# A change to a kernel

A Trainium2 kernel in raw Bass. Each change is traced through the code before it is run; then its result is given, and at the end why.

## The inputs

From the reference program:

~~~python
D_MODEL = 1024
BATCH = 1
SEQ = 1024
DEPTH = 2
DEC_BATCH = 1
DEC_SEQ = 32
PAST_LEN = 1024
CHUNK = 64
QBLOCK = 128
D_MIX = D_MODEL
M_HEADS = 8
M_DK = 64
M_DV = 64
M_WIDTH = M_HEADS * M_DV
A_HEADS = 8
NOPE_DIM = 64
ROPE_DIM = 32
V_DIM = 64
A_WIDTH = A_HEADS * V_DIM
Q_RANK = 256
KV_RANK = 256
ROPE_THETA = 10000.0
D_FF = -(-8 * D_MODEL // (3 * 256)) * 256
RMS_EPS = 1e-6
F_BIAS_INIT = 3.0
ATTN_SCALE = (NOPE_DIM + ROPE_DIM) ** -0.5
IN_SIZES = (M_HEADS * M_DK, M_HEADS * M_DK, M_WIDTH, M_WIDTH, 2 * M_HEADS, Q_RANK, KV_RANK, ROPE_DIM)
D_IN = 2 * M_HEADS * M_DK + 2 * M_WIDTH + 2 * M_HEADS + Q_RANK + KV_RANK + ROPE_DIM
kernel_name = "hymba_mlstm_mla_streaming_step"
_drawn_inputs = setup_inputs
def setup_inputs(seed: int = 0) -> dict:
    key = jax.random.key(seed)
    ks = jax.random.split(key, 24)
    f32 = jnp.float32
    def nrm(k, shape, scale):
        return jax.random.normal(k, shape, f32) * scale
    def gain(k, shape):
        return 1.0 + 0.05 * jax.random.normal(k, shape, f32)
    b_gates = jnp.concatenate([nrm(ks[8], (DEPTH, M_HEADS), 0.1),
                               F_BIAS_INIT + nrm(ks[9], (DEPTH, M_HEADS), 0.5)], axis=-1)
    return {
        "x_prompt": nrm(ks[0], (BATCH, SEQ, D_MODEL), 1.0),
        "x_sample": nrm(ks[1], (DEC_BATCH, DEC_SEQ, D_MODEL), 1.0),
        "cache_ckv": nrm(ks[2], (DEPTH, DEC_BATCH, PAST_LEN, KV_RANK), 1.0),
        "cache_krope": nrm(ks[3], (DEPTH, DEC_BATCH, PAST_LEN, ROPE_DIM), 1.0),
        "state_mlstm_C": nrm(ks[4], (DEPTH, DEC_BATCH, M_HEADS, M_DK, M_DV), 0.5),
        "state_mlstm_n": nrm(ks[5], (DEPTH, DEC_BATCH, M_HEADS, M_DK), 0.5),
        "state_mlstm_m": nrm(ks[6], (DEPTH, DEC_BATCH, M_HEADS), 1.0),
        "g_pre_mix": gain(ks[10], (DEPTH, D_MODEL)),
        "g_post_mix": gain(ks[11], (DEPTH, D_MODEL)),
        "g_pre_ffn": gain(ks[12], (DEPTH, D_MODEL)),
        "g_post_ffn": gain(ks[13], (DEPTH, D_MODEL)),
        "w_in": nrm(ks[7], (DEPTH, D_MODEL, D_IN), D_MODEL ** -0.5),
        "b_gates": b_gates,
        "g_mlstm_head": gain(ks[14], (DEPTH, M_WIDTH)),
        "g_q_norm": gain(ks[15], (DEPTH, Q_RANK)),
        "w_uq": nrm(ks[16], (DEPTH, Q_RANK, A_HEADS * (NOPE_DIM + ROPE_DIM)), Q_RANK ** -0.5),
        "g_kv_norm": gain(ks[17], (DEPTH, KV_RANK)),
        "w_ukv": nrm(ks[18], (DEPTH, KV_RANK, A_HEADS * (NOPE_DIM + V_DIM)), KV_RANK ** -0.5),
        "w_out": nrm(ks[19], (DEPTH, D_MIX, D_MODEL), D_MIX ** -0.5),
        "w_ffn_in": nrm(ks[20], (DEPTH, D_MODEL, 2 * D_FF), D_MODEL ** -0.5),
        "w_ffn_out": nrm(ks[21], (DEPTH, D_FF, D_MODEL), D_FF ** -0.5),
    }
def setup_inputs(seed=0):
    import zlib
    import numpy as np
    out = dict(_drawn_inputs(seed))
    spreads = {}
    factors = {'g_q_norm': 4.183}
    for name, (base, spread) in spreads.items():
        noise = np.random.default_rng([zlib.crc32(name.encode()), seed]).standard_normal(out[name].shape)
        drawn = base * np.exp(spread * noise) if base else spread * noise
        out[name] = jnp.asarray(drawn.astype(out[name].dtype))
    for name, factor in factors.items():
        out[name] = (out[name] * factor).astype(out[name].dtype)
    return out
~~~

## The kernel

This version passes the check below. Parts that the changes do not touch are left out, as marked.

~~~python
from contextlib import ExitStack
import concourse.bass as bass
from concourse import mybir
F32 = mybir.dt.float32
F32R = mybir.dt.float32r
ALU = mybir.AluOpType
ACT = mybir.ActivationFunctionType
AX = mybir.AxisListType.X
P = 128
D = 1024
KT = D // P
SEQ, DEC, PAST = 1024, 32, 1024
T = SEQ + DEC
NG = 3
TG = T // NG
LAYERS = 2
HEADS, HD = 8, 64
PAIRS = HEADS // 2
ROPE = 32
RANK = 256
# ... lines 21 to 26 left out
KEYS = T + PAST
HB = HD + 1
SLAB = 1024
BANK = 512
# ... lines 31 to 41 left out
SET_PAIRS, SET_OUT, SET_FFN = 1, (21, 0), (25, 4)
SET_USES = (91, 70)
TILES = 161
TILE_PAIRS, TILE_LATENT, TILE_OUT, TILE_FFN = 1, 17, 21, 29
NORMS = 6
# ... lines 47 to 51 left out
BLOCKS = [(_kt, _kt * P, 512) for _kt in range(4)] + [(_kt, max(512, _kt * P), SEQ) for _kt in range(8)]
# ... lines 53 to 55 left out
def encoder_step(nc, a, o):
    with ExitStack() as ctx:
        base = -(-nc.sbuf_base // 32) * 32
        room = (nc.sbuf_usable_end - base) // 32 * 32
        ctx.enter_context(nc.sbuf_tensor("arena", [P, room // 4], F32))
        place = [0]
        def home(name, col, cols, dt=F32, rows=P):
            return nc.alloc_sbuf_tensor_at(name, [rows, cols], dt, offset=base + 4 * col)
# ... lines 64 to 68 left out
        def sem(name):
            return ctx.enter_context(nc.semaphore(name))
        X = sb("residual", KT * T)
        Y = sb("branch", KT * T)
        STAGE = place[0]
# ... lines 74 to 77 left out
        W2 = sb("work", 2 * T)
        SS = sb("sum_squares", T)
        RS = sb("rstd", T)
        N4COL = place[0]
        N4 = sb("gates_by_token", CH * 32)
        UCOL = place[0]
        UROW = sb("b_minus_m", TP, rows=8)
        TRIG = home("trig", UCOL, T)[64:128, :]
        IDN = sb("identity", P)
        ONES = sb("ones", P)
# ... lines 88 to 96 left out
        SMALL = sb("small", 64)
# ... lines 98 to 100 left out
        PS = ctx.enter_context(nc.psum_tensor("acc", [P, 8 * BANK], F32))
        x_spill = nc.dram_tensor("x_spill", [P, KT * T], F32, kind="Internal").ap()
        def bank(b, w, rows=(0, P), off=0):
            return PS[rows[0]:rows[1], b * BANK + off:b * BANK + off + w]
        def pset(s, rows=(0, P)):
            return PS[rows[0]:rows[1], 3 * s * BANK:3 * (s + 1) * BANK].rearrange("p (n c) -> p n c", n=3)[:, :, 0:TG]
        def by(ap, n):
            return ap.rearrange("p (n c) -> p n c", n=n)
# ... lines 109 to 112 left out
        def xt(k):
            return X[:, k * T:(k + 1) * T]
        def yt(k):
            return Y[:, k * T:(k + 1) * T]
        QT, KTT, VT, OM = X[:, 0:TP], X[:, TP:2 * TP], X[:, 2 * TP:3 * TP], X[:, 3 * TP:3 * TP + T]
        KW = X[:, 4 * TP:5 * TP]
        VX = X[:, 5 * TP:5 * TP + CH * 2 * HB]
        C0 = 5 * TP + CH * 2 * HB
        CS = X[:, C0:C0 + 11 * 2 * HB]
        def cs(c, rows=(0, P), cols=(0, 2 * HB)):
            return X[rows[0]:rows[1], C0 + c * 2 * HB + cols[0]:C0 + c * 2 * HB + cols[1]]
        def gt(i, c0=0, c1=TP):
            return Y[0:8, i * TP + c0:i * TP + c1]
        G4 = 5 * TP
        QTS = (QT, Y[:, 4 * T:4 * T + TP])
        KTS = (KTT, Y[:, 4 * T + TP:4 * T + 2 * TP])
# ... lines 129 to 136 stand in the diff
        CQH, CQL = home("cq_hi", STAGE, 2 * T, F32R), home("cq_lo", STAGE + 2 * T, 2 * T, F32R)
        CKH, CKL = home("ckv_hi", STAGE + 4 * T, 2 * T, F32R), home("ckv_lo", STAGE + 6 * T, 2 * T, F32R)
        HEAD0, HEAD1 = STAGE + 8 * T, STAGE + 8 * T + 4 * SEQ
        QH = [home(f"q_hi{i}", c, SEQ, F32R) for i, c in enumerate((HEAD0, HEAD1))]
        QL = [home(f"q_lo{i}", c + SEQ, SEQ, F32R) for i, c in enumerate((HEAD0, HEAD1))]
        KH = [home(f"k_hi{i}", c + 2 * SEQ, SEQ, F32R) for i, c in enumerate((HEAD0, HEAD1))]
# ... lines 143 to 152 stand in the diff
        PTT = Y[:, 4 * T:4 * T + 2048]
        QS, PT9 = home("sample_q", N4COL, 256), home("sample_p_new", N4COL, 256)
        KRF = Y[64:96, 6 * T:6 * T + KEYS]
        KRRAW = 7 * T
        VN = X[:, 0:8 * 768]
        QF = X[0:96, 6144:6144 + SEQ]
        KF = X[0:64, 7168:7168 + SEQ], W2[0:64, T:T + SEQ]
        WUKT = W2[0:64, 0:2048]
        PR = [SS[:, 0:BANK], SS[:, BANK:2 * BANK], RS[:, 0:BANK], RS[:, BANK:2 * BANK]]
# ... lines 162 to 164 left out
        raw_free = [sem("raw_free0"), sem("raw_free1")]
        slab_ready = [sem(f"slab_ready{i}") for i in range(3)]
        slab_free = [sem(f"slab_free{i}") for i in range(3)]
        tile_done = sem("tile_done")
        emptied = [sem("set_emptied0"), sem("set_emptied1")]
# ... lines 170 to 176 stand in the diff
        gate_exps, gate_turned, gates_ready = sem("gate_exps"), sem("gate_turned"), sem("gates_ready")
        m_stored = sem("m_stored")
        mixer_cleared = sem("mixer_cleared")
        state_loaded, state_stored, states_ready = sem("state_loaded"), sem("state_stored"), sem("states_ready")
        chain_done, vx_tail, kv_turned, vx_ready, kw_ready, upd_ready = sem("chain_done"), sem("vx_tail"), sem("kv_turned"), sem("vx_ready"), sem("kw_ready"), sem("upd_ready")
        u_split, u_ready, pt_ready = sem("u_split"), sem("u_ready"), sem("pt_ready")
# ... lines 183 to 185 left out
        cache_loaded, rows_known = sem("cache_loaded"), sem("rows_known")
        lat_scaled, lat_hi, lat_ready = sem("lat_scaled"), sem("lat_hi"), sem("lat_ready")
        cache_turned, cache_taken, new_taken = sem("cache_turned"), sem("cache_taken"), sem("new_taken")
        kr_mul, kr_turned, kr_full = sem("kr_mul"), sem("kr_turned"), sem("kr_full")
# ... lines 190 to 213 left out
        def _(sp):
# ... lines 215 to 225 left out
            for l in range(LAYERS):
                one = bass.ds(l, 1)
                sp.wait_ge(raw_free[0], l * RAW_USES[0] + 1)
                g = RAW[:, 0:SLAB].rearrange("p (k c) -> p k c", k=KT)
                for dst, src, n in ((0, COL_G, 8), (32, COL_G + 8, 8), (64, COL_KR, 32), (96, COL_KR + 16, 16), (112, COL_KR, 16)):
                    sp.dma_start(g[:, :, dst:dst + n], w_in[one, :, :, src:src + n].rearrange("l p k c -> (l p) k c")).then_inc(gate_raw_landed, 16)
# ... lines 232 to 246 left out
                for p in range(PAIRS - 1):
                    for i in range(3):
                        pair_slab(p + 1, i)
                    sp.wait_ge(chain_done, l * PAIRS + p + 1)
# ... lines 251 to 254 left out
                sp.wait_ge(chain_done, (l + 1) * PAIRS)
                latent_slab(3)
                store_states(PAIRS - 1)
                for k in range(2):
                    sp.wait_ge(raw_free[k], l * RAW_USES[k] + RAW_UQ[k] + 1)
                    hs = RAW[:, k * SLAB:(k + 1) * SLAB].rearrange("p (h c) -> p h c", h=HEADS)
                    for dst, src, n in ((0, 0, 96), (96, 80, 16), (112, 64, 16)):
                        sp.dma_start(hs[:, :, dst:dst + n], w_uq[one, :, k, :, src:src + n].rearrange("l p h c -> (l p) h c")).then_inc(uq_landed[k], 16)
# ... lines 263 to 287 left out
        def _(pool):
# ... lines 289 to 291 left out
            def split(l, slot, use, landed, count, to=None, to_use=None):
# ... lines 293 to 297 left out
                pool.tensor_tensor(hi, raw, ONES[:, 0:1].broadcast_to([P, SLAB]), ALU.mult)
# ... lines 299 to 305 left out
                    pool.wait_ge(hi_ready, (l * 2 + i) * KT + k + 1)
                    pool.tensor_tensor(HL[:, k * T:(k + 1) * T], yt(k), HH[:, k * T:(k + 1) * T], ALU.subtract).then_inc(h_ready_pool, 1)
            with pool.Fori(0, LAYERS) as l:
                split(l, 0, 0, gate_raw_landed, (l + 1) * 16 * 5)
                before_norm(l, 0)
# ... lines 311 to 324 stand in the diff
                    for e in range(2):
                        raw = RAW[:, k * SLAB:(k + 1) * SLAB].rearrange("p (h s c) -> p s h c", s=2, h=HEADS)[:, e]
                        hi, lo = wide(WKH[:, k * SLAB:(k + 1) * SLAB])[:, e], wide(WKL[:, k * SLAB:(k + 1) * SLAB])[:, e]
                        pool.tensor_tensor(hi, raw, ONES[:, 0:1].unsqueeze(2).broadcast_to([P, HEADS, HD]), ALU.mult)
                        pool.drain()
# ... lines 330 to 332 left out
                places = IDN[96:112, 96:104].unsqueeze(2).broadcast_to([16, 8, 64])
                column = lambda c: RC[96:112, c:c + 1].unsqueeze(2).broadcast_to([16, 8, 64])
                def constant_rows(i):
                    pool.tensor_tensor(chunk(KH[i], 0), column(0), column(0), ALU.mult)
                    pool.tensor_tensor(chunk(KH[i], 1), places, column(0), ALU.add)
# ... lines 338 to 340 left out
                    pool.tensor_tensor(chunk(QH[i], 0), places, column(1), ALU.mult)
                    pool.tensor_tensor(chunk(QH[i], 1), column(2), column(2), ALU.mult)
# ... lines 343 to 346 left out
                    pool.tensor_tensor(KL[i][64:96], KRF[:, 0:SEQ], KH[i][64:96], ALU.subtract)
# ... lines 348 to 360 left out
                pool.wait_ge(lat_ready, l * 4 + 4)
                pool.wait_ge(new_taken, l + 1)
                one32 = ONES[:, 0:1].unsqueeze(2).broadcast_to([P, 32, HD])
                pool.tensor_tensor(VN.rearrange("p (j c) -> p j c", c=192)[:, :, 64:128], one32, one32, ALU.mult).then_inc(v_ones, 1)
# ... lines 365 to 386 left out
        def _(pe):
# ... lines 388 to 393 left out
            def wait_set(l, s, use):
                pe.wait_ge(emptied[s], l * SET_USES[s] + use + 1)
# ... lines 396 to 423 left out
            def mean_square(l, i, summed, count, total=SS):
                pe.wait_ge(summed, count)
                for n in range(NG):
                    mm = pe.matmul(bank(n, TG), ONES[:, :], total[:, n * TG:(n + 1) * TG], start=True, stop=True)
                mm.then_inc(ms_ready, 1)
            def sum_squares(l, i):
                for k in range(KT):
# ... lines 431 to 434 left out
                    mm.then_inc(sq_added if k < KT - 1 else ms_ready, 1)
# ... lines 436 to 446 left out
            with pe.Fori(0, LAYERS) as l:
                sum_squares(l, 0)
                mm = product(l, 0, 0, 0, 0, ready=h_tile(l, 0))
                mm.then_inc(tile_done, 1)
                pe.drain().then_inc(slab_free[0], 1)
                def fill(p, a, b):
                    for t in range(a, b):
# ... lines 454 to 456 left out
                        if k == KT - 1:
                            mm.then_inc(tile_done, 1)
                def mlstm(p, par):
# ... lines 460 to 467 left out
                    pe.transpose(bank(7, P, off=P), KTS[par][:, last], IDN[:, :]).then_inc(kv_turned, 1)
# ... lines 469 to 487 left out
                    pe.wait_ge(u_split, l + 1)
                    pe.wait_ge(states_ready, u + 1)
                    u_rows(0)
                    for g in range(3):
# ... lines 492 to 519 left out
                        for c in range(CG):
                            mm = pe.transpose(bank(6, P, off=c * P), HBUF[:, c * P:(c + 1) * P], IDN[:, :])
# ... lines 522 to 526 left out
                for c in range(CH):
                    mm = pe.transpose(PS[:, 3 * BANK + c * P:3 * BANK + (c + 1) * P], X[:, G4 + c * P:G4 + (c + 1) * P], IDN[:, :])
                for j in range(PAIRS):
                    mm = pe.matmul(bank(6, CH, off=j * CH), SEL[:, j * P:(j + 1) * P], SMALL[0:8, 40:40 + CH], start=True, stop=True)
                mm.then_inc(gate_turned, 1)
                fill(0, 2 * KT, 4 * KT)
                pe.drain().then_inc(slab_free[1], 1)
                pe.wait_ge(gates_ready, l + 1)
                mlstm(0, 0)
                mlstm(1, 1)
# ... lines 537 to 552 stand in the diff
                    h, k = j // 2, j % 2
                    out, src = PS[0:64, 3 * BANK + j * P:3 * BANK + (j + 1) * P], RAW[:, k * SLAB + h * P:k * SLAB + h * P + 64]
                    if j == 0:
                        pe.matmul(out, src, IDN[:, :], start=True, stop=True)
# ... lines 557 to 566 stand in the diff
                            w, x = slice(k * SLAB + h * P, k * SLAB + (h + 1) * P), slice(k * T + n * BANK, k * T + (n + 1) * BANK)
                            mm = three(bank(n, BANK), SH[:, w], SL[:, w], CQH[:, x], CQL[:, x], k == 0, k == 1)
                    mm.then_inc(q_proj, 1)
                    if h == HEADS - 1:
                        pe.drain().then_inc(slab_free[0], 1)
                        pe.drain().then_inc(slab_free[1], 1)
                def k_pair(p):
                    for n in range(2):
                        for k in range(2):
                            w, x = slice(k * SLAB + p * P, k * SLAB + (p + 1) * P), slice(k * T + n * BANK, k * T + (n + 1) * BANK)
                            mm = three(bank(n, BANK), WKH[:, w], WKL[:, w], CKH[:, x], CKL[:, x], k == 0, k == 1)
# ... lines 578 to 580 left out
                    for j in range(j0, j1):
                        i, k0, k1 = MAX_BLOCKS[j]
                        if j >= len(banks):
                            pe.wait_ge(smax_taken, hd * NM + j - len(banks) + 1)
                        pe.matmul(bank(banks[j % len(banks)], k1 - k0), QH[i2][0:MROWS, i * P:(i + 1) * P], KH[i2][0:MROWS, k0:k1], start=True, stop=True)                          .then_inc(smax_ready, 1)
# ... lines 586 to 592 stand in the diff
                q_head(0)
                for h in range(HEADS):
                    for k in range(2):
                        w, x = slice(k * SLAB + h * P, k * SLAB + (h + 1) * P), slice(k * T + SEQ, k * T + T)
                        mm = three(bank(2, DEC, off=h * DEC), SH[:, w], SL[:, w], CQH[:, x], CQL[:, x], k == 0, k == 1)
# ... lines 598 to 600 left out
                for c in range(CH):
                    w = P if c < CH - 1 else DEC
# ... lines 603 to 605 left out
                    for j in range(2):
                        pe.transpose(bank(b, P, (0, w), j * P), X[:, (2 + j) * T + c * P:(2 + j) * T + c * P + w], IDN[:, :])
                    pe.transpose(bank(b, ROPE, (0, w), 2 * P), KRF[:, c * P:c * P + w], IDN[64:96, 64:96]).then_inc(nat_turned, 1)
                pe.wait_ge(sq_nope, l + 1)
                for h in range(HEADS):
                    for k in range(2):
                        mm = pe.matmul(bank(7, DEC, off=k * 256 + h * DEC), WUKT[:, (2 * h + k) * P:(2 * h + k + 1) * P],
                                       QS[0:64, h * DEC:(h + 1) * DEC], start=True, stop=True)
                mm.then_inc(absorbed, 1)
                pe.wait_ge(lat_ready, l * 4 + 4)
                pe.wait_ge(wkv_ready, (l + 1) * 2)
                for kt in range(8):
                    b = 3 + kt % 4
                    if kt >= 4:
                        pe.wait_ge((v_even, v_odd)[kt % 2], l * 4 + (kt - 4) // 2 + 1)
                    else:
                        pe.wait_ge(nat_staged, l * CH + (9 if kt == 0 else kt + 5))
# ... lines 623 to 650 left out
                for e in range(2):
# ... lines 652 to 656 left out
                    pe.transpose(PS[0:DEC, at + SEQ:at + SEQ + P], src[:, 0:DEC], IDN[:, :]).then_inc(ss_turned, 1)
# ... lines 658 to 677 left out
                def scores(h, b):
                    hd, i2 = l * HEADS + h, h % 2
                    kt, q0, q1 = BLOCKS[b]
# ... lines 681 to 688 left out
                def mixed(h, b):
                    hd = l * HEADS + h
                    kt, q0, q1 = BLOCKS[b]
# ... lines 692 to 700 left out
                    pe.matmul(PS[:, 6 * BANK + q0:6 * BANK + q1], VN[:, v:v + P], PR[b % 4][:, 0:q1 - q0], start=kt == 0,
                              stop=kt == (3 if b < NHALF else 7)).then_inc(pv_done, 1)
# ... lines 703 to 727 left out
                with pe.Fori(0, KT // 2) as m:
                    product(l, 0, SLAB_OUT[0] + m, 0, SET_OUT[0] + m, ready=lambda k: pe.wait_ge(mix_ready, l * KT + k + 1)).then_inc(tile_done, 1)
                    product(l, 1, SLAB_OUT[1] + m, 1, SET_OUT[1] + m, frees=(0,)).then_inc(tile_done, 1)
# ... lines 731 to 733 left out
                def inner(step, s, set_use, frees, ready=None):
                    slot, use = step
                    product(l, slot, use, s, set_use, frees, ready).then_inc(tile_done, 1)
                def outer(g, slots, s0, set_uses, frees):
# ... lines 738 to 740 left out
                    for m in range(KT):
# ... lines 742 to 753 left out
                        mm.then_inc(tile_done, 1)
# ... lines 755 to 781 left out
        def _(act):
            def square(l, i, k, src):
                act.activation(W2[:, (k % 2) * T:(k % 2 + 1) * T], src, ACT.Square).then_inc(sq_ready, 1)
# ... lines 785 to 790 left out
            def rstd(l, i, width, out=RS):
                act.wait_ge(ms_ready, l * NORMS + i + 1)
                act.activation(by(out[:, 0:T], 3), pset(0), ACT.Ln, bias=CONST[:, 0:1], scale=1.0 / width)
                act.drain()
                act.activation(out[:, 0:T], out[:, 0:T], ACT.Exp, scale=-0.5).then_inc(rs_ready, 1)
            def hi_of_h(l, i):
                for k in range(KT):
                    act.wait_ge(scaled, l * 2 * KT + i * KT + k + 1)
                    act.activation(HH[:, k * T:(k + 1) * T], yt(k), ACT.Copy).then_inc(hi_ready, 1)
            act.dma_start(IDN[:, :], a["identity"]).then_inc(const_loaded, 16)
# ... lines 801 to 807 left out
            act.dma_start(W2[0:DEC, 0:D], a["x_sample"][0, :, :]).then_inc(x_loaded[4], 16)
            with nc.allow_non_contiguous_dma("gains, once"):
# ... lines 810 to 813 left out
                act.dma_start(by(GM[:, :], LAYERS), a["g_mlstm_head"].rearrange("l (k p) -> p l k", p=P),
# ... lines 815 to 826 left out
                act.dma_start(ONES[:, :], a["ones"]).then_inc(const_loaded, 16)
                act.dma_start(SMALL[:, :], a["zeros"]).then_inc(const_loaded, 16)
                act.dma_start(TRIG, a["trig"]).then_inc(const_loaded, 16)
            act.wait_ge(const_loaded, CONSTS)
            with act.Fori(0, LAYERS) as l:
                one = bass.ds(l, 1)
                act.preload_act_table_set("natural_log_exp_and_others")
                squares_of_x(l, 0, x_ready)
# ... lines 835 to 847 stand in the diff
                        act.activation(by(dst[:, 0:T], 3), pset(0), func, scale=scale).then_inc(emptied[0], 1)
                act.wait_ge(f_ready, l + 1)
                act.activation(gt(3, 0, T), gt(2, 0, T), ACT.Exp)
                act.drain()
# ... lines 852 to 855 left out
                act.activation(SMALL[0:8, 40:40 + CH], SMALL[0:8, 30:30 + CH], ACT.Exp)
                act.activation(X[0:8, G4:G4 + TP], gt(1), ACT.Exp).then_inc(gate_exps, 1)
                act.activation(X[32:40, G4:G4 + TP], gt(4), ACT.Exp).then_inc(gate_exps, 1)
                act.activation(X[64:72, G4:G4 + TP], gt(2), ACT.Exp, scale=-1.0).then_inc(gate_exps, 1)
                act.activation(X[96:104, G4:G4 + TP], gt(0), ACT.Copy).then_inc(gate_exps, 1)
                with nc.allow_non_contiguous_dma("last m of each head"):
                    act.dma_start(o["m_prompt"][one, 0, :].rearrange("l h -> h l"), SMALL[0:8, 7:8], allow_slow_non_contiguous=True).then_inc(m_stored, 16)
                    act.dma_start(o["m_sample"][one, 0, :].rearrange("l h -> h l"), SMALL[0:8, 8:9], allow_slow_non_contiguous=True).then_inc(m_stored, 16)
                def mlstm(p, par):
                    u = l * PAIRS + p
# ... lines 866 to 869 left out
                    act.activation(vx[:, CH - 1:CH], bank(7, P).rearrange("p (c h e) -> p c h e", c=1, h=2), ACT.Copy).then_inc(vx_tail, 1)
                    act.activation(vx[:, 0:CH - 1], PS[:, 3 * BANK:5 * BANK].rearrange("p (c h e) -> p c h e", c=CH - 1, h=2), ACT.Copy).then_inc(vx_ready, 1)
                    def exps(g):
# ... lines 873 to 875 left out
                        for h in range(2):
                            for c in range(CG):
                                q = PTG[g % 2][:, (3 * h + c) * P:(3 * h + c + 1) * P]
                                j = (g * CG + c) * 32 + 24 + h
                                bias = N4[:, j + 2 * p:j + 2 * p + 1] if isinstance(p, int) else N4[:, bass.ds(j + 2 * p, 1)]
# ... lines 881 to 883 left out
                    for h in range(2):
                        r, j = (64 * h, 64 * h + 64), HB * h
                        act.dma_start(cs(10, r, (j, j + HD)), a["state_mlstm_C"][one, 0, bass.ds(2 * p + h, 1), :, :].rearrange("l h d e -> (l h d) e"))\
                           .then_inc(state_loaded, 16)
                        act.dma_start(cs(10, r, (j + HD, j + HB)), a["state_mlstm_n"][one, 0, bass.ds(2 * p + h, 1), :].rearrange("l h d -> (l h d)").unsqueeze(1))\
                           .then_inc(state_loaded, 16)
                    for g in range(3):
# ... lines 891 to 896 left out
                        act.activation(SMALL[:, 48:54], SMALL[:, 48:54], ACT.Ln, bias=CONST[:, 0:1], scale=1.0 / HD)
                        act.drain()
                        act.activation(SMALL[:, 48:54], SMALL[:, 48:54], ACT.Exp, scale=-0.5).then_inc(rr_ready, 1)
                        fill(p + 1, 1 - par, f + 4, f + 8)
                    fill(p + 1, 1 - par, 30, 32)
                fill(0, 0, KT, 4 * KT)
                mlstm(0, 0)
# ... lines 904 to 926 stand in the diff
                def q_nope_part(h):
                    hd = l * HEADS + h
                    act.wait_ge(q_proj, hd + 1)
                    if h:
                        act.wait_ge(q_split, hd)
                    act.activation(QF[0:64], PS[0:64, 0:SEQ], ACT.Copy).then_inc(q_nope, 1)
                def q_hi_part(h):
                    act.drain()
                    act.wait_ge(qf_ready, l * HEADS + h + 1)
                    act.activation(QH[h % 2][0:96], QF, ACT.Copy).then_inc(qhi_ready, 1)
                def k_hi_part(h):
                    act.wait_ge(kf_ready, l * HEADS + h + 1)
                    act.activation(KH[h % 2][0:64], KF[h % 2], ACT.Copy).then_inc(khi_ready, 1)
                q_nope_part(0)
                act.wait_ge(sq_proj, l + 1)
                act.activation(QS[0:64, :], bank(2, 256, (0, 64)), ACT.Copy).then_inc(sq_nope, 1)
                act.wait_ge(kr_full, l + 1)
                act.activation(KH[0][64:96], KRF[:, 0:SEQ], ACT.Copy).then_inc(krope_hi, 1)
                for c in range(CH):
                    w = P if c < CH - 1 else DEC
                    act.wait_ge(nat_turned, l * CH + c + 1)
                    act.activation(NAT[0:w, c * 288:(c + 1) * 288], bank(3 + c % 4, 288, (0, w)), ACT.Copy).then_inc(nat_staged, 1)
# ... lines 949 to 952 left out
                act.dma_start(o["new_ckv_prompt"][one, 0, :, :].rearrange("l (c t) e -> t (l c) e", t=P), rows[:, :, 0:RANK]).then_inc(nat_stored, 16)
                act.dma_start(o["new_krope_prompt"][one, 0, :, :].rearrange("l (c t) e -> t (l c) e", t=P), rows[:, :, RANK:288]).then_inc(nat_stored, 16)
                act.dma_start(o["new_ckv_sample"][one, 0, :, :].rearrange("l t c -> (l t) c"), NAT[0:DEC, last:last + RANK]).then_inc(nat_stored, 16)
                act.dma_start(o["new_krope_sample"][one, 0, :, :].rearrange("l t c -> (l t) c"), NAT[0:DEC, last + RANK:last + 288]).then_inc(nat_stored, 16)
                v4 = VN.rearrange("p (t j c) -> p t j c", t=8, j=PAIRS)
                act.wait_ge(lat_ready, l * 4 + 4)
                act.wait_ge(new_taken, l + 1)
                for kt in range(0, 8, 2):
                    act.wait_ge(v_proj, l * 8 + kt + 1)
                    src = bank(3 + kt % 4, BANK).rearrange("p (j e c) -> p j e c", j=PAIRS, e=2)
                    act.activation(v4[:, kt, :, 0:64], src[:, :, 0], ACT.Copy)
                    act.activation(v4[:, kt, :, 128:192], src[:, :, 1], ACT.Copy).then_inc(v_even, 1)
                k_hi_part(0)
                for e in range(2):
                    act.wait_ge(ss_max, l * 2 + e + 1)
                    act.activation(by((SS, RS)[e][:, 0:T], 3), pset(1 - e), ACT.Exp, bias=SMALL[:, 22 + e:23 + e], scale=SCALE,
                                   accum_out=SMALL[:, 24 + e:25 + e]).then_inc(ss_exp, 1)
                act.wait_ge(ss_turned, l * 2 + 2)
                act.activation(PTT.rearrange("p (t c) -> p t c", t=8)[:, :, P:2 * P], by(PS[:, 0:SEQ], 8), ACT.Copy)
                act.activation(PT9[0:DEC, P:2 * P], bank(2, P, (0, DEC)), ACT.Copy).then_inc(pt_second, 1)
                act.wait_ge(ss_mixed, l + 1)
                act.activation(OCH[:, :], bank(7, 512), ACT.Copy).then_inc(oc_hi, 1)
# ... lines 975 to 981 left out
                for h in range(HEADS):
                    hd, n = l * HEADS + h, h + 1
                    for b in range(NB):
                        kt, q0, q1 = BLOCKS[b]
# ... lines 986 to 993 left out
                        if n == 1 and b == 3:
                            act.wait_ge(attn_out, l + 1)
                            act.wait_ge(nat_stored, (l + 1) * 64)
                            act.activation(KH[1][64:96], KRF[:, 0:SEQ], ACT.Copy).then_inc(krope_hi, 1)
# ... lines 998 to 1006 left out
                act.dma_start(X[:, :], x_spill).then_inc(x_back, 16)
                for k in range(KT):
                    act.activation(HH[:, k * T:(k + 1) * T], yt(k), ACT.Copy).then_inc(mix_hi, 1)
                with act.Fori(0, KT // 2) as m:
                    for i in range(2):
                        act.wait_ge(emptied[i], l * SET_USES[i] + SET_OUT[i] + m + 2)
# ... lines 1013 to 1018 left out
                act.wait_ge(tile_done, l * TILES + TILE_FFN + 1)
                act.activation(by(W2[:, 0:T], 3), pset(0), ACT.Silu).then_inc(emptied[0], 1)
                with act.Fori(0, FG - 1) as g:
                    base = l * TILES + TILE_FFN + 12 * g
                    act.wait_ge(tile_done, base + 3)
                    act.wait_ge(ff_ready, (l * FG + g) * 2 + 1)
                    act.activation(by(W2[:, T:2 * T], 3), pset(0), ACT.Silu).then_inc(emptied[0], 1)
                    act.wait_ge(tile_done, base + 5)
                    act.activation(by(W2[:, 0:T], 3), pset(0), ACT.Silu).then_inc(emptied[0], 1)
                act.wait_ge(tile_done, l * TILES + TILE_FFN + 12 * (FG - 1) + 3)
                act.wait_ge(ff_ready, (l * FG + FG - 1) * 2 + 1)
                act.activation(by(W2[:, T:2 * T], 3), pset(0), ACT.Silu).then_inc(emptied[0], 1)
# ... lines 1031 to 1037 left out
            for c in range(CH):
                act.wait_ge(out_staged, c + 1)
                if c < CH - 1:
                    act.dma_start(o["y_prompt"][0, c * P:(c + 1) * P, :], Y[:, c * D:(c + 1) * D]).then_inc(out_stored, 16)
                else:
                    act.dma_start(o["y_sample"][0, :, :], W2[0:DEC, 0:D]).then_inc(out_stored, 16)
            act.wait_ge(out_stored, 16 * CH)
            act.wait_ge(m_stored, 32 * LAYERS)
            act.wait_ge(state_stored, 16 + 128 * PAIRS * LAYERS)
            act.wait_ge(nat_stored, 64 * LAYERS)
        @block.vector
        def _(dve):
            def add_square(l, i, k, n):
                dve.drain()
                dve.wait_ge(sq_ready, (l * 4 + i) * KT + k + 1)
                dve.tensor_tensor(SS[:, :], SS[:, :], W2[:, n * T:(n + 1) * T], ALU.add).then_inc(sq_added, 1)
            def normed(l, i, norm):
                dve.wait_ge(rs_ready, l * NORMS + norm + 1)
# ... lines 1056 to 1067 left out
            def residual(l, norm, gain, signal):
                dve.wait_ge(rs_ready, l * NORMS + norm + 1)
                for k in range(KT):
# ... lines 1071 to 1073 left out
                    dve.tensor_tensor(xt(k), xt(k), yt(k), ALU.add).then_inc(signal, 1)
            for s in range(2):
                dve.memset(SH[:, s * SLAB:(s + 1) * SLAB].bitcast(F32), 0.0).then_inc(slab_free[s], 1)
                dve.memset(RS[:, 32 + 8 * s:40 + 8 * s], 0.0).then_inc(emptied[s], 1)
            dve.memset(RH[:, 2 * T:2 * T + SLAB].bitcast(F32), 0.0).then_inc(slab_free[2], 1)
            dve.memset(RS[:, 0:8], 0.0).then_inc(mout_done, 1)
            dve.memset(RS[:, 16:24], 0.0).then_inc(state_stored, 16)
# ... lines 1081 to 1091 left out
            dve.memset(SMALL[0:8, 60:61], 0.0).then_inc(rows_known, 1)
            for c in range(CH):
# ... lines 1094 to 1096 left out
                dve.tensor_copy(X[:, :].rearrange("p (k c) -> p k c", k=KT)[:, :, c * P:c * P + w], src).then_inc(in_taken, 1)
            dve.drain()
            dve.memset(RS[:, 24:32], 0.0).then_inc(x_ready, KT)
            with dve.Fori(0, LAYERS) as l:
# ... lines 1101 to 1104 left out
                dve.wait_ge(tile_done, l * TILES + 1)
# ... lines 1106 to 1108 left out
                dve.tensor_copy(g3(1), pset(0, (32, 40))).then_inc(emptied[0], 1)
# ... lines 1110 to 1112 left out
                dve.scalar_tensor_tensor(out=gt(2, 0, T), in0=gt(1, 0, T), scalar=-1.0, in1=gt(1, 0, T), op0=ALU.mult, op1=ALU.min).then_inc(f_ready, 1)
# ... lines 1114 to 1143 left out
                dve.memset(SMALL[0:8, 60:61], 0.0).then_inc(args_ready, 1)
# ... lines 1145 to 1148 left out
                dve.tensor_tensor(ULO[:, :], UROW[:, :], UHI[:, :], ALU.subtract).then_inc(u_split, 1)
# ... lines 1150 to 1154 left out
                dve.memset(SMALL[0:8, 60:61], 0.0).then_inc(gates_ready, 1)
# ... lines 1156 to 1161 left out
                dve.memset(SMALL[0:8, 60:61], 0.0).then_inc(mixer_cleared, 1)
                def mlstm(p, par):
# ... lines 1164 to 1173 left out
                    dve.tensor_tensor(kw[:, CH - 1:CH], bank(7, P, off=P).rearrange("p (c h e) -> p c h e", c=1, h=2),
                                      per_token(1, CH - 1, CH, HD), ALU.mult).then_inc(kw_ready, 1)
                    dve.wait_ge(upd_ready, u + 1)
                    dve.wait_ge(state_stored, u * 128 + 16)
                    dve.tensor_tensor(X[:, C0 + 2 * HB:C0 + 10 * 2 * HB].rearrange("p (g c e) -> p g c e", g=3, c=3),
                                      PS[:, 3 * BANK:6 * BANK].rearrange("p (g r) -> p g r", g=3)[:, :, 0:6 * HB].rearrange("p g (c e) -> p g c e", c=3),
                                      BM[:, :].unsqueeze(1).unsqueeze(1).broadcast_to([P, 3, 3, 2 * HB]), ALU.mult).then_inc(states_ready, 1)
# ... lines 1181 to 1190 left out
                    for g in range(3):
# ... lines 1192 to 1204 left out
                        dve.scalar_tensor_tensor(out=r6, in0=den, scalar=-1.0, in1=den, op0=ALU.mult, op1=ALU.max)
# ... lines 1206 to 1209 left out
                        dve.reciprocal(SMALL[:, 32:38], SMALL[:, 32:38])
                        dve.drain()
                        wide = lambda ap: ap.rearrange("p (c h) -> p c h", c=3).unsqueeze(3).broadcast_to([P, 3, 2, HD])
                        dve.tensor_tensor(c6(HBUF), c6(T1)[:, :, :, 0:HD], wide(SMALL[:, 32:38]), ALU.mult)
                        dve.drain()
                        dve.tensor_tensor(SQ, HBUF, HBUF, ALU.mult)
                        dve.drain()
                        dve.tensor_reduce(SMALL[:, 48:54], SQ.rearrange("p (c e) -> p c e", c=6), AX, ALU.add).then_inc(ms_head, 1)
                        dve.wait_ge(rr_ready, n + 1)
                        dve.tensor_tensor(c6(HBUF), c6(HBUF), wide(SMALL[:, 48:54]), ALU.mult).then_inc(hn_ready, 1)
                        dve.wait_ge(ht_ready, n + 1)
                        w = 384 if g < 2 else 256 + DEC
                        dve.scalar_tensor_tensor(out=Y[:, ds(p * T + g * 384, w)], in0=bank(6, w), scalar=GM[:, bass.ds(l * PAIRS + p, 1)],
                                                 in1=OMS[par][:, g * 384:g * 384 + w], op0=ALU.mult, op1=ALU.mult).then_inc(mout_done, 1)
                        if g == 0:
                            chain(CH - 1, CH)
                            dve.memset(SMALL[0:8, 60:61], 0.0).then_inc(chain_done, 1)
                mlstm(0, 0)
# ... lines 1228 to 1236 stand in the diff
                        t = X[:, (2 * i + j) * T:(2 * i + j + 1) * T]
                        dve.scalar_tensor_tensor(out=t, in0=t, scalar=GC[:, bass.ds(l * 4 + 2 * i + j, 1)], in1=LRS[i][:, 0:T],
                                                 op0=ALU.mult, op1=ALU.mult).then_inc(lat_scaled, 1)
                def latent_lo(i):
                    for j in range(2):
                        dve.wait_ge(lat_hi, l * 4 + 2 * i + j + 1)
# ... lines 1243 to 1256 stand in the diff
                    hd = l * HEADS + h
                    dve.wait_ge(q_proj, hd + 1)
                    dve.tensor_tensor(W2[64:128, T:T + SEQ], PS[64:128, 0:SEQ], TRIG[:, 0:SEQ], ALU.mult).then_inc(q_rope, 1)
                    dve.drain()
                    if h:
                        dve.wait_ge(q_split, hd)
                    dve.tensor_tensor(QF[64:96], W2[64:96, T:T + SEQ], W2[96:128, T:T + SEQ], ALU.add).then_inc(qf_ready, 1)
                def k_parts(p):
                    dve.wait_ge(k_proj, l * PAIRS + p + 1)
                    if p:
                        dve.wait_ge(k_split, l * HEADS + 2 * p)
                    for e in range(2):
                        dve.tensor_copy(KF[e], PS[64 * e:64 * e + 64, 0:SEQ]).then_inc(kf_ready, 1)
                def max_parts(h, j0, j1, banks):
                    for j in range(j0, j1):
                        i, k0, k1 = MAX_BLOCKS[j]
                        col = MAXT[:, 8 + i:9 + i] if k0 == 0 else SMALL[:, 26 + i:27 + i]
                        dve.wait_ge(smax_ready, (l * HEADS + h) * NM + j + 1)
                        dve.tensor_reduce(col, bank(banks[j % len(banks)], k1 - k0), AX, ALU.max).then_inc(smax_taken, 1)
                def max_whole():
                    dve.drain()
                    dve.tensor_tensor(MAXT[:, 12:16], MAXT[:, 12:16], SMALL[:, 30:34], ALU.max).then_inc(max_ready, 1)
                def max_rows(h, b):
                    dve.wait_ge(m_turned, l * HEADS + h + 1)
                    dve.tensor_tensor(by(QH[h % 2][96:112], 8), bank(b, P, (0, 16)).unsqueeze(1).broadcast_to([16, 8, P]),
                                      DM[:, :].unsqueeze(2).broadcast_to([16, 8, P]), ALU.mult).then_inc(m_ready, 1)
                dve.wait_ge(state_stored, (l + 1) * PAIRS * 128 + 16)
# ... lines 1284 to 1289 left out
                dve.tensor_tensor(QS[64:96, :], W2[64:96, T:T + 256], W2[96:128, T:T + 256], ALU.add).then_inc(sq_rope, 1)
# ... lines 1291 to 1295 left out
                for kt in range(1, 8, 2):
                    dve.wait_ge(v_proj, l * 8 + kt + 1)
                    src = bank(3 + kt % 4, BANK).rearrange("p (j e c) -> p j e c", j=PAIRS, e=2)
                    dve.tensor_copy(v4[:, kt, :, 0:64], src[:, :, 0])
                    dve.tensor_copy(v4[:, kt, :, 128:192], src[:, :, 1]).then_inc(v_odd, 1)
                k_parts(0)
                for e in range(2):
# ... lines 1303 to 1305 left out
                    dve.tensor_scalar(SMALL[:, 22 + e:23 + e], SMALL[:, 20 + e:21 + e], -SCALE, None, ALU.mult).then_inc(ss_max, 1)
                for e in range(2):
# ... lines 1308 to 1311 left out
                    dve.tensor_scalar(p, p, SMALL[:, 26 + e:27 + e], None, ALU.mult).then_inc(ss_probs, 1)
# ... lines 1313 to 1316 left out
                dve.tensor_copy(PT9[0:DEC, 0:P], bank(5, P, (0, DEC))).then_inc(pt_first, 1)
# ... lines 1318 to 1326 left out
                def finish(h, e):
# ... lines 1328 to 1330 left out
                    dve.tensor_tensor(Y[r, at:at + BANK], PS[r, (6 + e) * BANK:(7 + e) * BANK], W2[r, e * BANK:(e + 1) * BANK], ALU.mult).then_inc(prompt_out, 1)
# ... lines 1332 to 1352 left out
                with dve.Fori(0, KT // 2) as m:
                    for i in range(2):
                        dve.wait_ge(tile_done, l * TILES + TILE_OUT + 2 * m + i + 1)
                        dve.tensor_copy(by(Y[:, bass.ds((2 * m + i) * T, T)], 3), pset(i)).then_inc(emptied[i], 1)
# ... lines 1357 to 1365 left out
                def inner(g, j, tile, gate_emptied):
                    w, f = slice(j * T, (j + 1) * T), slice(j * T, (j + 1) * T)
                    dve.wait_ge(tile_done, tile + 1)
                    dve.wait_ge(emptied[0], gate_emptied)
                    dve.tensor_tensor(by(W2[:, w], 3), pset(1), by(W2[:, w], 3), ALU.mult).then_inc(emptied[1], 1)
# ... lines 1371 to 1373 left out
                    dve.tensor_tensor(RL[:, f], W2[:, w], RH[:, f], ALU.subtract).then_inc(ff_ready, 1)
                def outer(tile, s0, last=False):
                    for m in range(KT):
                        s = (s0 + m) % 2
                        dve.wait_ge(tile_done, tile + m + 1)
                        dve.tensor_tensor(by(yt(m), 3), pset(s), by(yt(m), 3), ALU.add).then_inc(emptied[s], 1)
# ... lines 1380 to 1448 left out
~~~

## The check

Each version is built for the chip and then run in the instruction-level simulator with its race detector on. The run must end, and the outputs must be finite and agree with the reference within bounds. A version can fail by a data race, a semaphore race, a deadlock, NaN or inf, wrong values, a read of memory that it has not written, or a refusal by the build. The simulator fills memory that was never written with NaN and refuses most reads of bytes that still belong to an earlier tile.

## Change 1, to the kernel above

~~~diff
--- before.py
+++ after.py
@@ -129,8 +129,6 @@
         OMS = (OM, RS)
         PTG = (W2[:, 0:6 * P], Y[:, 4 * T + 2 * TP:4 * T + 2 * TP + 6 * P])
         WT = W2[:, 6 * P:12 * P]
-        LSQ = (W2[:, 0:T], W2[:, T:2 * T]), (X[:, 4 * T:5 * T], RS[:, :])
-        LSUM = SS, X[:, 4 * T:5 * T]
         LRS = RS, W2[:, 0:T]
         T1 = W2[:, 12 * P:12 * P + 3 * 2 * HB]
         HBUF, SQ = SS[:, 0:3 * P], SS[:, 3 * P:6 * P]
@@ -143,10 +141,11 @@
         KL = [home(f"k_lo{i}", c + 3 * SEQ, SEQ, F32R) for i, c in enumerate((HEAD0, HEAD1))]
         NAT, QA = home("latent_rows", HEAD1, CH * 288), home("sample_absorbed", HEAD1 + CH * 288, 512)
         OCH, OCL = home("sample_latent_hi", HEAD1 + CH * 288, 512, F32R), home("sample_latent_lo", HEAD1 + CH * 288 + 512, 512, F32R)
-        CKN = home("cache_krope_rows", HEAD1 + 4 * SEQ, 256)
         W0 = STAGE + 16 * T
         WKH, WKL = home("w_ukv_hi", W0, 2 * SLAB, F32R), home("w_ukv_lo", W0 + 2 * SLAB, 2 * SLAB, F32R)
         CN = home("cache_ckv_rows", W0 + 4 * SLAB, 2048)
+        LSQ = X[:, 4 * T:5 * T], home("cq_square", W0 + 2560, T), W2[:, 0:T], W2[:, T:2 * T]
+        CKN = home("cache_krope_rows", W0 + 2560 + T, 256)
         UHI, ULO = home("u_hi", W0, TP, F32R, 8), home("u_lo", W0 + TP, TP, F32R, 8)
         IDR, CMR = home("identity_r", W0 + 2 * TP, P, F32R), home("causal_r", W0 + 2 * TP + P, P, F32R)
         CT = Y[:, 4 * T:6 * T]
@@ -170,7 +169,7 @@
         x_ready, x_spilled, x_back = sem("x_ready"), sem("x_spilled"), sem("x_back")
         in_turned, in_taken = sem("in_turned"), sem("in_taken")
         sq_ready, sq_added = sem("sq_ready"), sem("sq_added")
-        csq_ready, csq_added = sem("csq_ready"), sem("csq_added")
+        csq_ready = sem("csq_ready")
         ms_ready, rs_ready = sem("ms_ready"), sem("rs_ready")
         scaled, hi_ready, h_ready, h_ready_pool = sem("scaled"), sem("hi_ready"), sem("h_ready"), sem("h_ready_pool")
         f_ready, softplus_ready, args_ready = sem("f_ready"), sem("softplus_ready"), sem("args_ready")
@@ -311,14 +310,15 @@
                 with pool.Fori(0, PAIRS) as p:
                     for i in range(4):
                         plain_split(l, i % 2, RAW_PAIRS[i % 2] + 2 * p + i // 2, 1 - i % 2)
+                pool.wait_ge(u_split, l + 1)
+                pool.tensor_tensor(Y[64:128, KRRAW:KRRAW + T], Y[64:128, KRRAW:KRRAW + T], TRIG, ALU.mult).then_inc(kr_mul, 1)
+                pool.drain()
                 for i in range(4):
                     plain_split(l, i % 2, RAW_LATENT[i % 2] + i // 2, 1 - i % 2)
                 for k in range(2):
                     split(l, k, RAW_UQ[k], uq_landed[k], (l + 1) * 48, k, SLAB_UQ[k])
-                pool.wait_ge(tile_done, l * TILES + TILE_OUT)
-                pool.wait_ge(csq_added, l * 2 + 1)
-                pool.tensor_tensor(W2[64:128, T:2 * T], Y[64:128, KRRAW:KRRAW + T], TRIG, ALU.mult).then_inc(kr_mul, 1)
-                pool.drain()
+                pool.wait_ge(lat_ready, l * 4 + 2)
+                pool.wait_ge(kr_full, l + 1)
                 wide = lambda t: t.rearrange("p (s h c) -> p s h c", s=2, h=HEADS)
                 for k in range(2):
                     pool.wait_ge(raw_landed[k], (l * RAW_PLAIN + RAW_UKV[k] - (2 - k) + 1) * 16)
@@ -537,16 +537,28 @@
                 mlstm(2, 0)
                 mlstm(PAIRS - 1, 1)
                 pe.wait_ge(mout_done, l * PAIRS * 3 + PAIRS * 3 + 1)
-                mean_square(l, 1, csq_added, l * 2 + 1)
                 pe.wait_ge(cache_loaded, (l + 1) * 32)
-                for kt in range(2):
+                for t in range(8):
+                    mm = pe.transpose(PS[0:ROPE, 5 * BANK + t * P:5 * BANK + (t + 1) * P], CKN[:, t * ROPE:(t + 1) * ROPE], IDN[:, :])
+                mm.then_inc(kr_turned, 1)
+                def cache_half(kt, b):
                     for t in range(8):
-                        mm = pe.transpose(PS[:, 3 * BANK + (kt * 8 + t) * P:3 * BANK + (kt * 8 + t + 1) * P],
-                                          CN[:, t * 256 + kt * P:t * 256 + (kt + 1) * P], IDN[:, :])
-                mm.then_inc(cache_turned, 1)
+                        mm = pe.transpose(PS[:, b * BANK + t * P:b * BANK + (t + 1) * P], CN[:, t * 256 + kt * P:t * 256 + (kt + 1) * P], IDN[:, :])
+                    mm.then_inc(cache_turned, 1)
+                def latent_squares(i):
+                    for j in range(2):
+                        pe.wait_ge(csq_ready, l * 4 + 2 * i + j + 1)
+                        for n in range(NG):
+                            mm = pe.matmul(bank(n, TG), ONES[:, :], LSQ[2 * i + j][:, n * TG:(n + 1) * TG], start=j == 0, stop=j == 1)
+                    mm.then_inc(ms_ready, 1)
+                cache_half(0, 3)
+                wait_set(l, 0, SET_OUT[0])
+                latent_squares(0)
+                pe.wait_ge(kr_full, l + 1)
+                cache_half(1, 5)
                 pe.wait_ge(rs_ready, l * NORMS + 2)
-                mean_square(l, 2, csq_added, l * 2 + 2, LSUM[1])
-                pe.wait_ge(cache_taken, l + 1)
+                latent_squares(1)
+                pe.wait_ge(cache_taken, (l + 1) * 2)
                 for k in range(2):
                     pe.wait_ge(raw_landed[k], (l * RAW_PLAIN + RAW_UKV[k] - (2 - k) + 1) * 16)
                 for j in range(2 * HEADS):
@@ -557,10 +569,6 @@
                     else:
                         mm = pe.transpose(out, src, IDN[:, :])
                 mm.then_inc(wuk_turned, 1)
-                pe.wait_ge(rs_ready, l * NORMS + 3)
-                for t in range(8):
-                    mm = pe.transpose(PS[0:ROPE, t * P:(t + 1) * P], CKN[:, t * ROPE:(t + 1) * ROPE], IDN[:, :])
-                mm.then_inc(kr_turned, 1)
                 def q_head(h):
                     for n in range(2):
                         for k in range(2):
@@ -586,7 +594,7 @@
                 def turn_max(h, b):
                     pe.wait_ge(max_ready, l * HEADS + h + 1)
                     pe.transpose(bank(b, P, (0, 16)), MAXT[:, :], IDN[:, :]).then_inc(m_turned, 1)
-                pe.wait_ge(kr_full, l + 1)
+                pe.wait_ge(rs_ready, l * NORMS + 3)
                 pe.wait_ge(lat_ready, l * 4 + 2)
                 wait_slab(l, 0, SLAB_UQ[0])
                 wait_slab(l, 1, SLAB_UQ[1])
@@ -835,13 +843,17 @@
                 act.dma_start(x_spill, X[:, :]).then_inc(x_spilled, 16)
                 act.dma_start(CN[:, :].rearrange("p (t c) -> p t c", t=8),
                               a["cache_ckv"][one, 0, :, :].rearrange("l (t p) c -> p (l t) c", p=P)).then_inc(cache_loaded, 16)
+                act.dma_start(CKN[:, :].rearrange("p (t c) -> p t c", t=8),
+                              a["cache_krope"][one, 0, :, :].rearrange("l (t p) c -> p (l t) c", p=P)).then_inc(cache_loaded, 16)
                 rstd(l, 0, D)
                 hi_of_h(l, 0)
                 def fill(p, par, a, b):
                     for i in range(a // KT, b // KT):
                         act.wait_ge(tile_done, l * TILES + TILE_PAIRS + 4 * p + i + 1)
-                        if isinstance(p, int) and p == PAIRS:
+                        if p == PAIRS:
                             dst, func, scale = X[:, i * T:(i + 1) * T], ACT.Copy, 1.0
+                            if i < 2:
+                                act.activation(by(LSQ[i], 3), pset(0), ACT.Square).then_inc(csq_ready, 1)
                         else:
                             dst, func, scale = ((QTS[par], ACT.Copy, 1.0), (KTS[par], ACT.Copy, HD ** -0.5), (VT, ACT.Copy, 1.0),
                                                 (OMS[par], ACT.Sigmoid, 1.0))[i]
@@ -904,23 +916,23 @@
                 mlstm(1, 1)
                 mlstm(2, 0)
                 mlstm(PAIRS - 1, 1)
+                act.drain()
                 act.wait_ge(mout_done, (l + 1) * PAIRS * 3 + 1)
-                act.dma_start(CKN[:, :].rearrange("p (t c) -> p t c", t=8),
-                              a["cache_krope"][one, 0, :, :].rearrange("l (t p) c -> p (l t) c", p=P)).then_inc(cache_loaded, 16)
-                act.drain()
-                for i in range(2):
-                    for j in range(2):
-                        act.activation(LSQ[i][j], X[:, (2 * i + j) * T:(2 * i + j + 1) * T], ACT.Square).then_inc(csq_ready, 1)
-                act.wait_ge(csq_added, l * 2 + 2)
+                for j in range(2, 4):
+                    act.activation(LSQ[j], X[:, j * T:(j + 1) * T], ACT.Square).then_inc(csq_ready, 1)
                 rstd(l, 1, RANK, LRS[0])
-                act.wait_ge(cache_turned, l + 1)
-                act.activation(CT.rearrange("p (k c) -> p k c", k=2)[:, :, DEC:T], by(PS[:, 3 * BANK:7 * BANK], 2), ACT.Copy).then_inc(cache_taken, 1)
-                for i in range(2):
-                    if i == 1:
-                        rstd(l, 2, RANK, LRS[1])
+                def cache_half(kt, b):
+                    act.wait_ge(cache_turned, l * 2 + kt + 1)
+                    act.activation(CT[:, kt * T + DEC:(kt + 1) * T], PS[:, b * BANK:b * BANK + PAST], ACT.Copy).then_inc(cache_taken, 1)
+                def latent_hi(i):
                     for j in range(2):
                         act.wait_ge(lat_scaled, l * 4 + 2 * i + j + 1)
                         act.activation((CQH, CKH)[i][:, j * T:(j + 1) * T], X[:, (2 * i + j) * T:(2 * i + j + 1) * T], ACT.Copy).then_inc(lat_hi, 1)
+                cache_half(0, 3)
+                latent_hi(0)
+                rstd(l, 2, RANK, LRS[1])
+                cache_half(1, 5)
+                latent_hi(1)
                 act.wait_ge(wuk_turned, l + 1)
                 act.activation(WUKT, PS[0:64, 3 * BANK:7 * BANK], ACT.Copy).then_inc(wuk_taken, 1)
                 act.wait_ge(state_stored, (l + 1) * PAIRS * 128 + 16)
@@ -1228,9 +1240,6 @@
                 mlstm(1, 1)
                 mlstm(2, 0)
                 mlstm(PAIRS - 1, 1)
-                for i in range(2):
-                    dve.wait_ge(csq_ready, l * 4 + 2 * i + 2)
-                    dve.tensor_tensor(LSUM[i][:, 0:T], LSQ[i][0], LSQ[i][1], ALU.add).then_inc(csq_added, 1)
                 def scale_latent(i):
                     dve.wait_ge(rs_ready, l * NORMS + 2 + i)
                     for j in range(2):
@@ -1243,14 +1252,15 @@
                         dve.tensor_tensor((CQL, CKL)[i][:, j * T:(j + 1) * T], X[:, (2 * i + j) * T:(2 * i + j + 1) * T],
                                           (CQH, CKH)[i][:, j * T:(j + 1) * T], ALU.subtract).then_inc(lat_ready, 1)
                 dve.wait_ge(kr_mul, l + 1)
-                dve.tensor_tensor(KRF[:, 0:T], W2[64:96, T:2 * T], W2[96:128, T:2 * T], ALU.add)
+                dve.tensor_tensor(KRF[:, 0:T], Y[64:96, KRRAW:KRRAW + T], Y[96:128, KRRAW:KRRAW + T], ALU.add)
+                dve.drain()
+                dve.wait_ge(kr_turned, l + 1)
+                dve.tensor_copy(KRF[:, T:KEYS], PS[0:ROPE, 5 * BANK:5 * BANK + PAST])
+                dve.drain()
+                dve.memset(SMALL[0:8, 60:61], 0.0).then_inc(kr_full, 1)
                 scale_latent(0)
                 latent_lo(0)
                 scale_latent(1)
-                dve.wait_ge(kr_turned, l + 1)
-                dve.tensor_copy(KRF[:, T:KEYS], PS[0:ROPE, 0:PAST])
-                dve.drain()
-                dve.memset(SMALL[0:8, 60:61], 0.0).then_inc(kr_full, 1)
                 latent_lo(1)
                 dve.tensor_copy(CT.rearrange("p (k c) -> p k c", k=2)[:, :, 0:DEC], by(X[:, 2 * T:4 * T], 2)[:, :, SEQ:T]).then_inc(new_taken, 1)
                 def q_rope_part(h):
~~~

### Trace

1. The diff in order.
 - `LSQ`/`LSUM` are removed. `LSQ` becomes X[4T:5T], `cq_square` at W0+2560, and the two W2 halves. `CKN` moves to W0+2560+T.
 - `csq_added` is dropped.
 - Pool: the rope product becomes in place on Y[64:128, KRRAW], behind `u_split`. The waits before the w_ukv split become `lat_ready` and `kr_full`.
 - PE: key-rope transposes go first, into banks 5-6. Cache transposes are split into banks 3-4 and 5-6. `latent_squares` sums in PSUM banks 0-2.
 - PE: the old rope block goes, and `rs_ready` l*6+3 now stands before `q_head`.
 - Act: the CKN DMA moves early, `fill` squares latent tiles 0 and 1, and `cache_half`/`latent_hi` are interleaved.
 - DVE: the square sums go, and the KRF work precedes the scaling.

2. Layout at W0, in words. T=1056 and TP=1152. UHI is 0-1152, ULO 1152-2304, IDR 2304-2432, CMR 2432-2560. `cq_square` is 2560-3616 and CKN 3616-3872. WKH is 0-2048, WKL 2048-4096, CN 4096-6144. The new homes touch no mLSTM operand or CN, but both lie inside WKL.

3. Can pool's WKL writes hit `cq_square` or CKN before PE reads them? Pool waits `lat_ready, l * 4 + 2`. That follows `latent_lo(0)`, `scale_latent(0)`, `rs_ready` l*6+2 and ms_ready l*6+2, so PE has read LSQ[0] and LSQ[1]. It also waits `kr_full`, which DVE raises after `kr_turned`, so CKN is read. The same chain passes act's `mout_done` wait, which covers UHI to CMR. All four are closed.

4. Is CKN loaded too early? The DMA is issued after `squares_of_x(l, 0, x_ready)`. In layer 1, `x_ready` follows the previous residual, hence all earlier PE work, including reads of WKL and of FFN data in that area. Each layer adds 16+16 to `cache_loaded`, and PE waits (l+1)*32, the full total, so no partial count can pass.

5. LSQ[0] = X[4224:5280] overlaps OM (3456-4512) and KW (4608-5760) while `mlstm(3, 1)` still runs. Is either still needed? OM belongs to parity 0, and pair 3 uses RS. Pair 2's last OM read, columns 768-1056 (4224-4512), precedes all pair 3 work on DVE. KW of pair 3 is read by the updates; DVE waits `upd_ready, u + 1` before `states_ready` and `ms_head`. The visible `fill(p + 1, 1 - par, f + 4, f + 8)` follows `rr_ready`, whose input is the `ms_head` reduction. The values of f and the act wait are left out; the first tile needs eight fill steps, so its square falls at or after this call if f starts at 0. VX starts at 5760 and CS at 6930, clear of it. No printed line shows an early write.

6. The squares in `fill`: Square reads pset(0), then Copy reads it and increments `emptied[0]`. ScalarE is strict FIFO, so the count covers both reads. Set 0 uses before output are 1+16+4=21; with the initial one, `wait_set(l, 0, 21)` needs l*91+22, meaning every latent tile is emptied before `latent_squares(0)` writes banks 0-2. `csq_ready` gets 2 in fill and 2 later, matching l*4+1 to l*4+4.

7. LSQ[2] and LSQ[3] occupy W2. Act drains, waits `mout_done` (l+1)*12+1, then squares X[2T:4T], its own drained copies. W2's T1, WT and PTG are finished by then. LRS[1]=W2[0:T] is written only after ms_ready l*6+3, so PE has read both squares. RS, pair 3's gate, is also finished.

8. Accumulation: for each n, j=0 has start and j=1 has stop, one bank per n. The three groups are in three banks, so none clears another's bits, as the Trainium skill's PSUM page requires. `latent_squares(1)` waits rs_ready l*6+2, so act's Ln has read banks 0-2. `q_head` comes after rs_ready l*6+3, which keeps the moved guard.

9. Banks 3-6. Key rope uses 8*128=1024 words of banks 5-6. DVE copies them and raises `kr_full`; PE waits for it before `cache_half(1, 5)`. `cache_half(0, 3)` is in banks 3-4 while DVE reads 5-6: different banks. Act waits cache_turned l*2+1, then l*2+2; PE waits cache_taken (l+1)*2 before the w_uk transposes cover banks 3-6. No collision.

10. Rope in place. Pool multiplies rows 64-127 of Y[7392:8448] by TRIG, both from partition 64. The write of KRRAW is in omitted lines; `u_split` comes well after the gate set was emptied. PTG[1] ends at 7296, so mLSTM leaves this area alone. DVE then adds rows 64 and 96 into KRF[0:T], Y[6336:7392], which overlaps KTS[1] and PTG[1]; DVE has already passed the last `ht_ready`, after PE read KTS[1] and DVE itself read PTG[1].

11. KRF[T:KEYS] is Y[64:96, 7392:8416], the raw source itself. Does the copy overwrite it before the add reads? `dve.drain()` stands between. The add has SBUF inputs in quadrants 2 and 3, the hang-prone form on the Trainium skill's VectorE page; that drain also means no later instruction is exposed to it.

12. CT: halves write Y[4256:5280] and Y[5312:6336], below KRF and after `mout_done`. `new_taken` writes the other 32 columns of each half. The second half is complete before PE leaves its `cache_taken` wait, so later PE reads of CT are covered.

13. Is there a cycle? Pool's `kr_mul` adds only the wait for `u_split` to the pair splits before it. DVE needs that and PE's `kr_turned`, then raises `kr_full`. PE continues through `cache_half(1)`. Act does rstd 1, cache half 0, `latent_hi(0)`, served by DVE after `kr_full`; then rstd 2, which needs PE's squares(1), needing rs_ready l*6+2, already given. Pool's later wait on `lat_ready` +2 needs neither w_ukv nor PE's q heads. PE's w_uk needs only raw_landed. No cycle appears.

14. Weighing: every printed overlap has a closing wait. The riskiest new access is the early LSQ[0] square over KW; the residue is the unseen fill schedule. The forecast is a pass.

Verdict before the run: it passes the check (chance of passing: 83 in 100).

### Result

The version passed the check. It also gave the right result on a Trainium2 chip.

## Why change 1 passed

A near version failed with a data race:

~~~text
PsumBankConflict: PSUM bank conflict (core 0): PE WRITE(acc) and the earlier Activation READ(acc) both use PSUM bank 0, partitions 0-31, and nothing orders them: the earlier instruction is Activation instruction #204 and engine PE is only synchronized with Activation instructions through #203.
Prior Instruction I-7034 : ACT Activation wait:S[tile_done]>=R[Activation_tmp_7031] out=[dt.float32@residual_49_set+3168:[[8448, 128], [1, 1056]]] in=[dt.float32@acc_set:[[4096, 128], [512, 3], [1, 352]], 0, 1, 0] func=ActivationFunctionType.Copy  update:S[set_emptied0]++1
[cut]
~~~

From that version to this one:

~~~diff
--- before.py
+++ after.py
@@ -553,4 +553,5 @@
                     mm.then_inc(ms_ready, 1)
                 cache_half(0, 3)
+                wait_set(l, 0, SET_OUT[0])
                 latent_squares(0)
                 pe.wait_ge(kr_full, l + 1)
@@ -916,6 +917,6 @@
                 mlstm(2, 0)
                 mlstm(PAIRS - 1, 1)
+                act.drain()
                 act.wait_ge(mout_done, (l + 1) * PAIRS * 3 + 1)
-                act.drain()
                 for j in range(2, 4):
                     act.activation(LSQ[j], X[:, j * T:(j + 1) * T], ACT.Square).then_inc(csq_ready, 1)
~~~

The weak point is `latent_squares(0)`, which writes PSUM banks 0-2 while ScalarE may still be emptying set 0. Its own wait, `csq_ready` at l*4+1 and l*4+2, covers ScalarE's work only through the square of latent tile 1. `fill` still has the Copy of tile 3 to read from pset(0); the earlier Copies lie within the #203 through which the message has PE synchronized.

The line that holds is `wait_set(l, 0, SET_OUT[0])`. It needs `emptied[0]` at l*91+22: the initial increment, the gate tile, 16 pair tiles and 4 latent tiles sum to 22.

The near version lacked that line, and its message names the pair. PE's write to bank 0 met an Activation Copy reading `acc` and writing `residual` at +3168. That offset is 3T, so it is the Copy of tile 3, whose `set_emptied0` increment the added wait counts. PE was synchronized only through #203 and the Copy is #204.

The rule comes from the message: two engines' accesses to one PSUM bank in the same 32-partition quadrant need an order. The PSUM skill page agrees, by bank and quadrant, and adds that the hardware does not arbitrate. The near version on a chip: not run.

The trace in hindsight. The forecast was right. Step 6 decided it: it counted 22 increments of `emptied[0]` and closed banks 0-2 with the same wait whose absence made the near version fail. Step 13 names too few waits where it says that PE's w_uk needs only raw_landed: PE also waits for `cache_taken` there, as step 9 says, and that wait closes no cycle. Step 14 ranked the early LSQ[0] square over KW as riskiest; the near run points to the set 0 handover that step 6 had closed. Steps 5 and 10 rested partly on left-out lines (the value of f and act's waits; the write of KRRAW), and step 4 on the increments of `x_ready` for layer 1, whose call is also left out. The pass settles those doubts for the simulator, and the correct chip result shows no harm in the run made.

To carry over. When a reduction moves onto the tensor engine and writes PSUM banks that another engine empties, check that its wait covers the last read of those banks, not only the readiness of its own inputs.
